# A change to a kernel

A Trainium2 kernel in raw Bass. Each change is traced through the code before it is run; then its result is given, and at the end why.

## The inputs

From the reference program:

~~~python
D_MODEL = 1024
BATCH = 1
SEQ = 256
DEPTH = 2
GRID_W = 64
CTX_LEN = 256
N_EVEN = (DEPTH + 1) // 2
N_ODD = DEPTH // 2
EPS = 1e-6
ROPE_BASE = 10000.0
BLOCK = 128
F_GROUPS = 4
F_GROUP_DIM = 128
F_WIDTH = F_GROUPS * F_GROUP_DIM
MLA_HEADS = 8
MLA_NOPE = 64
MLA_ROPE = 32
MLA_V = 64
MLA_Q_RANK = 384
MLA_KV_RANK = 256
MLA_WIDTH = MLA_HEADS * MLA_V
MLA_SCALE = 1.0 / math.sqrt(MLA_NOPE + MLA_ROPE)
EVEN_SPLITS = (F_WIDTH, F_WIDTH, MLA_Q_RANK, MLA_KV_RANK, MLA_ROPE, MLA_WIDTH)
EVEN_IN = sum(EVEN_SPLITS)
KV_COL0 = 2 * F_WIDTH + MLA_Q_RANK
KV_COL1 = KV_COL0 + MLA_KV_RANK + MLA_ROPE
EVEN_OUT = F_WIDTH + MLA_WIDTH
GQA_HEADS = 16
GQA_KV_HEADS = 4
GQA_GROUP = GQA_HEADS // GQA_KV_HEADS
GQA_HEAD_DIM = 64
WINDOW = 128
GQA_Q = GQA_HEADS * GQA_HEAD_DIM
GQA_KV = GQA_KV_HEADS * GQA_HEAD_DIM
GQA_WIDTH = GQA_Q
GQA_SCALE = 1.0 / math.sqrt(GQA_HEAD_DIM)
ODD_SPLITS = (GQA_Q, GQA_KV, GQA_KV, GQA_WIDTH)
ODD_IN = sum(ODD_SPLITS)
HEAD_DIM = 64
N_BRANCH = 4
def setup_inputs(seed=0):
    out = dict(first_inputs(seed))
    for name, value in second_inputs(seed + 1).items():
        if name != "x":
            out[name + "_2"] = value
    return out
def setup_inputs(seed=0):
    import zlib
    import numpy as np
    out = dict(_drawn_inputs(seed))
    spreads = {}
    factors = {'ctx': 3.235,
     'b_mod': 4.642,
     'norm_g': 8.0,
     'e_q_norm': 8.0,
     'e_w_qb': 4.067,
     'e_kv_norm': 8.0,
     'o_sink': 8.0,
     'b_ada_2': 3.238,
     'pool_scale_2': 24.47,
     'b_up_2': 8.0}
    for name, (base, spread) in spreads.items():
        noise = np.random.default_rng([zlib.crc32(name.encode()), seed]).standard_normal(out[name].shape)
        drawn = base * np.exp(spread * noise) if base else spread * noise
        out[name] = __import__('jax').numpy.asarray(drawn.astype(out[name].dtype))
    for name, factor in factors.items():
        out[name] = (out[name] * factor).astype(out[name].dtype)
    return out
~~~

## The kernel

This version passes the check below. Parts that the changes do not touch are left out, as marked.

~~~python
from contextlib import ExitStack
import concourse.bass as bass
from concourse import mybir
F32 = mybir.dt.float32
F32R = mybir.dt.float32r
I32 = mybir.dt.int32
ALU = mybir.AluOpType
ACT = mybir.ActivationFunctionType
AX_X = mybir.AxisListType.X
P = 128
D = 1024
KD = D // P
N = 256
TC = N // P
TALL = 2 * TC
COLS = 512
FW, QR, KVR, ROPE = 512, 384, 256, 32
MH, NOPE = 8, 64
MHD = NOPE + ROPE
GH, GKV, HD = 16, 4, 64
GPAIRS = GH // 2
# ... lines 22 to 28 left out
RMS_EPS, LN_EPS = 1e-6, 1e-5
# ... lines 30 to 38 left out
V_C, V_CC, V_C2, V_NG, V_QN, V_KN, V_BM, V_N = 0, 8, 16, 24, 40, 43, 45, 61
# ... lines 40 to 62 left out
FIRST_MODS = [("shift0", 2, False), ("scale0", 2, False), ("shift1", 2, False),
              ("scale1", 2, False), ("gate0", 2, True), ("gate1", 1, True),
              ("next shift", 1, False), ("next scale", 1, False)]
PE_MODS = 2
START_ORDER = [(c, 2 * h + q) for h in range(2) for c in range(PE_MODS) for q in range(2)]
LAYER_MODS = [("g1", 1, True), ("sh2", 1, False), ("sc2", 1, False), ("g2", 1, True),
              ("next shift", 1, False), ("next scale", 1, False)]
def mod_jobs(mods, c, group):
    _, streams, rows = mods[c]
    if not rows:
        return [(("mod", c), group)]
    return [(("mod", c, v, h), group) for v in range(streams) for h in range(2)]
def first_jobs():
    lo, hi, last = (0, 1, 2, 3), (4, 5, 6, 7), (7,)
    jobs = [(("vec",), last)]
    for h in range(2):
        jobs += [(("mod rows", c, h), lo) for c in range(PE_MODS)]
        jobs += [(("xT", k), lo) for k in range(4 * h, 4 * h + 4)]
        jobs += [(("mod", c, h), (5 + c,)) for c in range(PE_MODS)]
# ... lines 82 to 94 stand in the diff
    for h in range(MH):
        jobs += [(("qT", h), (0, 1)), (("kT", h), (2, 3))]
    for h in range(MH + 2):
        if h < MH:
            jobs += [(("S", h, i), (0, 1)) for i in range(3)]
        if 1 <= h <= MH:
# ... lines 101 to 103 left out
        if h == 3:
            jobs += mod_jobs(FIRST_MODS, 4, last)
    jobs += [(("eout", h, t), lo) for h in range(2) for t in range(TALL)]
    jobs += mod_jobs(FIRST_MODS, 5, last)
    jobs += [(("oxT", k), lo) for k in range(KD)]
    jobs += [(("oq", h, t), hi) for h in range(2) for t in range(TC)]
    jobs += [(("okv", t), lo) for t in range(TALL)] + [(("og", m), hi) for m in range(4)]
    jobs += [(("oqT", i), lo) for i in range(4)] + [(("okT", g), lo) for g in range(GKV)]
# ... lines 112 to 122 left out
def layer_jobs():
    lo, hi = (0, 1, 2, 3), (4, 5, 6, 7)
    jobs = [(("xT", i), lo) for i in range(4)] + [(("cols",), (7,))]
# ... lines 126 to 153 left out
def place_jobs(jobs):
    turn, held, place = {}, [0] * 8, {}
    for name, group in jobs:
        n = turn.get(group, 0)
        turn[group] = n + 1
# ... lines 159 to 165 left out
COUNTS = {
    "dve_order": (0, 0), "act_order": (0, 0), "pool_order": (0, 0),
    "xn_ready": (2 * TALL, 2 * TC), "acc_used": (len(FIRST_MODS), len(LAYER_MODS)),
    "tanh_done": (12, 0), "q_lat": (4 + 4, 0), "kpe_ready": (1 + 2, 0), "okv_act": (2, 0),
    "even_high": (len(EVEN_SPLIT), 0), "even_low": (len(EVEN_SPLIT), 0), "even_free": (len(EVEN_SPLIT), 0),
# ... lines 171 to 180 stand in the diff
        self.layer = layer
        self.place = FIRST_PLACE if layer is None else LAYER_PLACE
        self.mods = FIRST_MODS if layer is None else LAYER_MODS
        self.slabs = FIRST_SLABS if layer is None else LAYER_SLABS
        self.splits = FIRST_SPLIT if layer is None else SPLIT_SLABS
    def of(self, before, per, n):
        return n if self.layer is None else self.layer * per + (before + n)
    def at(self, name, n):
        return self.of(*COUNTS[name], n)
# ... lines 190 to 192 left out
    def slab(self, name):
        n = self.slabs.index(name)
        if self.layer is None:
# ... lines 196 to 204 left out
    def biases(self, c):
        def count(mods, n):
            first = c % 2 + (PE_MODS if mods is FIRST_MODS else 0)
            return sum(m[1] for m in mods[first:n:2])
        return self.of(count(FIRST_MODS, len(FIRST_MODS)), count(LAYER_MODS, len(LAYER_MODS)),
                       count(self.mods, c + 1))
class Order:
    def __init__(self, eng, sem):
        self.eng, self.sem, self.n, self.start, self.sec = eng, sem, 0, 0, None
    def section(self, sec, per=0):
        self.sec, self.per = sec, per
        self.start, self.n = self.start + self.n, 0
    def link(self, ins):
        self.n += 1
        ins.then_inc(self.sem, 1)
# ... lines 220 to 226 stand in the diff
        def sb(name, shape, dt=F32, where=ctx):
            return where.enter_context(nc.sbuf_tensor(name, shape, dt))
# ... lines 229 to 239 left out
        vcol = sb("vector_columns", [P, V_N])
        ccol = sb("silu_c_columns", [P, 24])
        ctanh = sb("silu_c_tanh", [P, 24])
        mcol = sb("modulation_columns", [P, 2, 2 * KD])
        mcol2 = sb("modulation_columns_2", [P, 2, KD])
        grow1 = sb("gate_row", [P, D])
        stat = sb("statistics", [P, TALL, 12])
# ... lines 247 to 252 stand in the diff
        masks = sb("rounded_masks", [P, 3, P], F32R)
# ... lines 254 to 308 left out
        xn_o = sb("odd_xn", [P, TALL, D], where=odd)
# ... lines 310 to 323 left out
        oprob = sb("odd_prob", [P, 2, 2, TC, 2 * N], where=odd)
# ... lines 325 to 333 left out
        xn = sb("xn", [P, TC, D], where=hyb)
# ... lines 335 to 338 left out
        merged = sb("mergedT", [P, KD, N], where=hyb)
# ... lines 340 to 388 left out
        S = {name: sem(name) for name in COUNTS}
# ... lines 390 to 438 left out
        def mod_source(sec, c):
            name = sec.mods[c][0]
            if sec.layer is None and c < 6:
                n, at = int(name[-1]), D * ("shift", "scale", "gate").index(name[:-1])
                return t["w_mod"][n], t["b_mod"][n], at
            at = {"next shift": 0, "next scale": 1, "g1": 2, "sh2": 3, "sc2": 4, "g2": 5}[name]
# ... lines 445 to 451 left out
        def _(sp):
# ... lines 453 to 459 left out
            sp.dma_start(vrow[0:V_NG, 0:P][V_C:V_CC], t["c"].rearrange("o (k p) -> (o k) p", p=P)).then_inc(vecs_in, 16)
            sp.dma_start(vrow[V_CC:V_C2, 0:P], t["c_ctx"].rearrange("(k p) -> k p", p=P)).then_inc(vecs_in, 16)
            sp.dma_start(vrow[V_C2:V_NG, 0:P], t["c_2"].rearrange("o (k p) -> (o k) p", p=P)).then_inc(vecs_in, 16)
            sp.dma_start(vrow[V_NG:V_QN, 0:P], t["norm_g"].rearrange("l (k p) -> (l k) p", p=P)).then_inc(vecs_in, 16)
            sp.dma_start(vrow[V_QN:V_KN, 0:P], t["e_q_norm"].rearrange("o (k p) -> (o k) p", p=P)).then_inc(vecs_in, 16)
            sp.dma_start(vrow[V_KN:V_BM, 0:P], t["e_kv_norm"].rearrange("o (k p) -> (o k) p", p=P)).then_inc(vecs_in, 16)
            sp.dma_start(vrow[V_BM:V_N, 0:P], t["b_mod"][0, 0:PE_MODS * D].rearrange("(k p) -> k p", p=P)).then_inc(vecs_in, 16)
# ... lines 467 to 480 left out
        def _(pool):
# ... lines 482 to 485 left out
            def mod_start(sec, c):
                b = c % 2
                if sec.layer is not None or c >= PE_MODS + 2:
                    pool.wait_ge(S["acc_used"], sec.at("acc_used", c - 1))
                take_wait(0)
                w, bias, c0 = mod_source(sec, c)
                for v in range(sec.mods[c][1] if sec.layer is not None or c >= PE_MODS else 0):
                    order.link(pool.memset(acc[v][:, b, :], 0.0))
                    take_wait(1)
                    pool.dma_start(acc[v][0:1, b, :], bias[c0:c0 + D].unsqueeze(0)).then_inc(acc_init[b], 16)
            def mod_chunks(sec, c, *chunks):
                w, _, c0 = mod_source(sec, c)
                for q in chunks or range(4):
                    slot, before = sec.chunk(c, q)
                    if sec.layer is not None or before > 0:
                        pool.wait_ge(m_free[slot], before)
                    take_wait(2 + q)
                    col = c0 + COLS * (q // 2)
                    pool.dma_start(mring[:, slot, :].rearrange("p (k n) -> p k n", k=4),
                                   w.rearrange("(k p) n -> p k n", p=P)[:, 4 * (q % 2):4 * (q % 2) + 4, col:col + COLS]
                                   ).then_inc(m_full[slot], 16)
            def mod_part(sec, c):
                mod_start(sec, c)
                mod_chunks(sec, c)
            sec = Section()
            order.section(sec)
            for n, (c, q) in enumerate(START_ORDER):
                w, _, c0 = mod_source(sec, c)
                col = c0 + COLS * (q // 2)
                pool.dma_start(startw[n].rearrange("p (k n) -> p k n", k=4),
# ... lines 516 to 523 stand in the diff
                order.section(sec, POOL_LINKS)
                def add_terms(j, i):
                    n = 2 * (j - 2) + i
                    m = 4 * (j % 2) + 2 * i
                    b, done_ = sec.bank(("prod", j, i), 1)
                    pool.wait_ge(free[b], done_)
# ... lines 530 to 535 stand in the diff
                mod_chunks(sec, 2, 0, 1)
                for j in range(2, 8):
                    for i in range(2):
                        add_terms(j, i)
                    if j == 3:
                        mod_chunks(sec, 2, 2, 3)
                        mod_start(sec, 3)
                        mod_chunks(sec, 3, 0)
                    if j == 4:
# ... lines 545 to 552 stand in the diff
            sec = Section()
            def start(job):
                b, before = sec.bank(job, 0)
                if sec.layer is not None or before > 0:
                    pe.wait_ge(free[b], before)
                return bank[b]
            owed, last = [], [None, True]
            def track(ins):
                if owed and not last[1]:
                    last[0].then_inc(owed.pop(0), 1)
                last[0], last[1] = ins, False
# ... lines 564 to 566 left out
            def signal(ins, sem):
                assert ins is last[0]
# ... lines 569 to 573 left out
            def done(ins, job):
                signal(ins, full[sec.bank(job, 0)[0]])
# ... lines 576 to 578 left out
            def pay_owed(job):
                copied(job)
                o = bank[sec.bank(job, 0)[0]]
                while owed:
                    product(o[:, 0:1], ones, ones[:, 0:1], start=True, stop=True)
                    last[0].then_inc(owed.pop(0), 1)
# ... lines 585 to 618 left out
            def reduce_part(c):
                _, streams, rows = sec.mods[c]
                slot, before = sec.chunk(c, 3)
                pe.wait_ge(m_free[slot], before + 1)
                if rows:
                    for v in range(streams):
                        for h in range(2):
                            o = start(("mod", c, v, h))
                            ins = product(o[:, :], ones, acc[v][:, c % 2, COLS * h:COLS * h + COLS],
                                            start=True, stop=True)
                            done(ins, ("mod", c, v, h))
                else:
                    o = start(("mod", c))
                    for v in range(streams):
                        for k in range(KD):
                            ins = product(o[:, v * KD + k:v * KD + k + 1], acc[v][:, c % 2, P * k:P * k + P],
                                            ones[:, 0:1], start=True, stop=True)
                    done(ins, ("mod", c))
                signal(ins, S["acc_used"])
# ... lines 638 to 666 left out
            def turn(o, src, n, rows=P):
                return track(pe.transpose(o, src, ident[0:rows, 0:rows]))
# ... lines 669 to 672 left out
            def turn_x(name, src, ks, n0):
                pe.wait_ge(S["xn_ready"], sec.at("xn_ready", n0))
# ... lines 675 to 679 left out
            for half in range(2):
# ... lines 681 to 696 left out
                for c in range(PE_MODS):
                    o = start(("mod", c, half))
                    copied(("mod rows", c, half))
                    for k in range(4):
                        ins = turn(o[:, 2 * k:2 * k + 2], modrow[:, c, COLS * half + P * k:COLS * half + P * k + P], P,
                                   rows=2)
                    done(ins, ("mod", c, half))
# ... lines 704 to 711 left out
            features_out(both("fin"), [("fin", m) for m in range(4)], h_e, 2 * N, 1, wait=h_e_ready)
            features_out(both("fgate"), [("fgate", m) for m in range(4)], h_e, 2 * N, 1)
# ... lines 714 to 720 stand in the diff
                    copied(("fin", g))
                    for h in range(2):
# ... lines 723 to 727 left out
                        done(ins, ("f1", g, h))
                if g > 0:
# ... lines 730 to 732 left out
                    for s in range(2):
                        for i in range(TC):
                            for part in range(2):
                                seq = KE_SEQ + (2 * i + part) * N
                                ins = product(o[:, N * s:N * s + N],
                                                dft1[:, (g - 1) % 2, TC * s + i, P * part:P * part + P],
# ... lines 739 to 744 stand in the diff
            for name, n, src in (("qaT", 3, qn), ("kvaT", 2, kvn)):
                for k in range(n):
                    o = start((name, k))
                    for i in range(TALL):
                        ins = turn(o[:, P * i:P * i + P], src[:, i, P * k:P * k + P], P)
                    done(ins, (name, k))
# ... lines 751 to 779 left out
            for h in range(MH + 2):
# ... lines 781 to 792 left out
                if 1 <= h <= MH:
                    a = h - 1
                    pe.wait_ge(S["p_ready"], a + 1)
# ... lines 796 to 851 left out
            for g in range(GKV):
                o = start(("okT", g))
                for i in range(TALL):
                    ins = turn(o[:, P * i:P * i + P], okr[:, i, g, :, :].rearrange("p a b -> p (a b)"), P)
                done(ins, ("okT", g))
            pe.wait_ge(S["masks_ready"], 1)
            for p in range(GPAIRS + 2):
                if p < GPAIRS:
# ... lines 860 to 867 left out
                    for j in range(2):
                        for i in range(TC):
                            o, other = tiles[i, j], P * (1 - i)
# ... lines 871 to 888 stand in the diff
                    pv = start(("OPV", a))
                    for j in range(2):
                        for i in range(2):
                            copied(("OPT", a, j, i))
                    for kb in range(TALL):
                        for j in range(2):
                            r = HD * j
                            ins = product(pv[r:r + HD, 0:N], ov[:, kb, HD * g:HD * g + HD],
# ... lines 897 to 902 stand in the diff
                copied(("OPV", g))
# ... lines 904 to 906 left out
            reduce_part(7)
            pay_owed(("mod", 7))
            with pe.Fori(0, LAYERS) as l:
# ... lines 910 to 912 left out
                def u_split(n):
                    def wait(k):
                        if k % 2 == 0:
                            pe.wait_ge(S["u_ready"], sec.at("u_ready", 4 * n + k // 2 + 1))
                    return wait
                def turn_xn(name, n0):
                    pe.wait_ge(S["xn_ready"], sec.at("xn_ready", n0))
# ... lines 920 to 980 left out
                pe.wait_ge(S["rotated"], sec.at("rotated", 2))
# ... lines 982 to 988 left out
                def gate_tile(j):
# ... lines 990 to 992 left out
                    if n == 1:
                        pe.wait_ge(S["conv_ready"], sec.at("conv_ready", 1))
# ... lines 995 to 1006 left out
                for g in range(8):
                    if g < 4:
# ... lines 1009 to 1011 left out
                        tiles = [start(("S", g, j)) for j in range(2)]
# ... lines 1013 to 1018 left out
                        if g == 2:
                            pe.wait_ge(S["forget_ready"], sec.at("forget_ready", 1))
                            pe.wait_ge(S["sel_ready"], sec.at("sel_ready", 1))
# ... lines 1022 to 1047 left out
                    if g < 4:
                        for j in range(2):
                            pe.wait_ge(S["p_ready"], sec.at("p_ready", 2 * g + j + 1))
# ... lines 1051 to 1061 left out
                for j in range(9):
# ... lines 1063 to 1069 left out
                    if j >= 1:
                        d = j - 1
                        pe.wait_ge(S["hdn_ready"], sec.at("hdn_ready", d + 1))
# ... lines 1073 to 1088 left out
        def _(act):
# ... lines 1090 to 1109 left out
            def high(*names):
                for name in names:
                    for h in range(2):
# ... lines 1113 to 1115 left out
                        if sec.layer is not None or n >= SSLOTS:
                            act.wait_ge(S["split_free"], sec.at("split_free", n + 1 - SSLOTS))
# ... lines 1118 to 1122 left out
            act.activation(ctanh[:, :], vcol[:, 0:24], ACT.Tanh, scale=0.5).then_inc(S["ctanh_done"], 1)
            def modulate(name, dst, parts):
                for c in parts:
                    copied(("mod", c))
                for k in range(KD):
# ... lines 1128 to 1130 left out
                    for v in range(2):
                        ins = act.activation(dst(k)[:, N * v:N * v + N], o[:, N * v:N * v + N], ACT.Identity,
                                             bias=mcol[:, 0, v * KD + k:v * KD + k + 1],
                                             scale=mcol[:, 1, v * KD + k:v * KD + k + 1])
                    release(ins, (name, k))
            def tanh_tile(job, last_but_one, dst):
# ... lines 1137 to 1139 left out
                act.activation(dst, o[:, :], ACT.Tanh, scale=0.5).then_inc(S["tanh_done"], 1)
# ... lines 1141 to 1158 left out
            for h in range(2):
# ... lines 1160 to 1165 left out
                for k in range(4 * h, 4 * h + 4):
                    copied(("xT", k))
                    for v in range(2):
                        w = whole_e[:, k, N * v:N * v + N]
                        ins = act.activation(w, w, ACT.Identity, bias=mcol[:, 0, v * KD + k:v * KD + k + 1],
                                             scale=mcol[:, 1, v * KD + k:v * KD + k + 1])
                    ins.then_inc(S["h_whole"], 1)
            high_e("fgate", 0)
            act.wait_ge(S["h_ready"], KD)
# ... lines 1175 to 1191 left out
                tanh_tile(("mgate", m), ("mgate", m - 2) if m >= 2 else ("fgate", m + 2), tanh_e[:, m % 2, :])
# ... lines 1193 to 1255 left out
            for p in range(GPAIRS + 1):
                b = p % 2
                for j in range(2):
                    if p < GPAIRS:
                        h = 2 * p + j
                        act.wait_ge(S["max_ready"], 3 * MH + h + 1)
# ... lines 1262 to 1277 left out
            with act.Fori(0, LAYERS) as l:
# ... lines 1279 to 1281 left out
                act.wait_ge(S["x_out"], sec.at("x_out", 0))
# ... lines 1283 to 1319 left out
                act.wait_ge(S["cols_ready"], sec.at("cols_ready", 1))
# ... lines 1321 to 1342 left out
                act.activation(minus[:, :, :], selh[:, :, 0:P], ACT.Copy, scale=-1.0).then_inc(S["sel_ready"], 1)
                act.activation(forget[:, 3, :], forget[:, 2, :], ACT.Ln, bias=1.0).then_inc(S["forget_act"], 1)
# ... lines 1345 to 1359 left out
                for g in range(8):
                    if g < 4:
                        for j in range(2):
                            o = ready(("S", g, j))
                            act.wait_ge(S["max_ready"], sec.at("max_ready", 2 * g + j + 1))
# ... lines 1365 to 1378 left out
                act.wait_ge(S["norm1"], sec.at("norm1", 1))
# ... lines 1380 to 1398 left out
        def _(dve):
# ... lines 1400 to 1412 left out
            def gemv(c, q):
                b = c % 2
                _, streams, _ = sec.mods[c]
                slot, before = sec.chunk(c, q)
                dve.wait_ge(m_full[slot], before * 16 + 16)
                if q == 0:
                    dve.wait_ge(acc_init[b], sec.biases(c) * 16)
                first_block = sec.layer is None and c < 6
                w = mring[:, slot, :].rearrange("p (k n) -> p k n", k=4)
                for k in range(4):
                    for v in range(streams):
                        a = acc[v][:, b, COLS * (q // 2):COLS * (q // 2) + COLS]
                        col = (V_C + 8 * v if first_block else V_C2) + 4 * (q % 2) + k
                        ins = dve.scalar_tensor_tensor(out=a, in0=w[:, k, :], scalar=ccol[:, col:col + 1], in1=a,
                                                       op0=ALU.mult, op1=ALU.add)
                        if k == 3 and v == streams - 1:
                            ins.then_inc(m_free[slot], 1)
# ... lines 1430 to 1443 stand in the diff
                for _ in range(3):
                    link(dve.tensor_tensor(s, g, g, ALU.mult))
                    link(dve.scalar_tensor_tensor(out=s, in0=s, scalar=-0.5, in1=v, op0=ALU.mult, op1=ALU.mult))
# ... lines 1447 to 1452 stand in the diff
                link(ins)
# ... lines 1454 to 1464 stand in the diff
                    else:
                        ins = dve.tensor_scalar(dst[:, i, :], x[:, i, :], mv[:, i, 0:1], y[:, i:i + 1],
                                                ALU.subtract, ALU.mult)
                    ins.then_inc(S["xn_ready"], 1)
            def mod_columns(c, dst, scale, gains=None):
                _, streams, _ = sec.mods[c]
                o = ready(("mod", c))
                for v in range(streams):
                    src, d = o[:, KD * v:KD * v + KD], dst[:, scale, KD * v:KD * v + KD]
                    if not scale:
                        ins = dve.tensor_copy(d, src)
                    elif gains is None:
                        ins = dve.tensor_scalar(d, src, 1.0, None, ALU.add)
                    else:
                        ins = dve.scalar_tensor_tensor(out=d, in0=src, scalar=1.0, in1=gains, op0=ALU.add,
                                                       op1=ALU.mult)
                release(ins, ("mod", c))
# ... lines 1482 to 1523 left out
            def normalise(blocks, h):
                for i, p in enumerate(blocks):
                    ins = dve.tensor_scalar(p, p, rsum[:, h % 2, i:i + 1], None, ALU.mult)
                ins.then_inc(S["p_ready"], 1)
# ... lines 1528 to 1534 left out
            def low(name, *parts):
                for h in parts or range(2):
                    slot, _ = sec.slab((name, h))
                    n, s = sec.split((name, h))
                    dve.wait_ge(S["high_ready"], sec.at("high_ready", n + 1))
                    _, kn, cols = w_slab(name, h, 0)
                    hi, lo = (whigh_o, wlow_o) if sec.layer is None else (whigh, wlow)
# ... lines 1542 to 1548 left out
            dve.wait_ge(S["ctanh_done"], 1)
# ... lines 1550 to 1568 left out
            for q in range(2):
                gemv(2, q)
            low_e("fgate", 1)
            for q in range(2, 4):
                gemv(2, q)
            low_e("qa", 0)
            for m in range(4):
                gated_tile(("fgate", m), m, eyT[:, m, :], tanh_e[:, m % 2, :])
# ... lines 1577 to 1590 stand in the diff
                        dve.tensor_copy(kpe[:, i, 0, :], o[:, KVR:KVR + ROPE])
                    ins = dve.tensor_scalar(dst[:, i, :], o[:, 0:width], y[:, i:i + 1], None, ALU.mult)
# ... lines 1593 to 1610 stand in the diff
                src = kpe[:, i, 0, :].rearrange("p (h s n) -> p h s n", h=1, s=2)
                ps = [kpe[:, i, 1 + s, :].rearrange("p (h s n) -> p h s n", h=1, s=2) for s in range(2)]
                link(rotate(src, src, cos16[:, i, :], sin16[:, i, :], 1, 16, ps))
            for h in range(2):
                for i in range(TC):
                    o = ready(("qb", h, i))[:, 0:4 * MHD].rearrange("p (h n) -> p h n", h=4)
                    dst = qrow[:, i, 4 * h:4 * h + 4, :]
                    dve.tensor_copy(dst[:, :, 0:NOPE], o[:, :, 0:NOPE])
                    ps = [qrot[:, s, :].rearrange("p (h s n) -> p h s n", h=4, s=2) for s in range(2)]
                    ins = rotate(dst[:, :, NOPE:MHD].rearrange("p h (s n) -> p h s n", s=2),
# ... lines 1621 to 1634 left out
            for h in range(MH + 2):
# ... lines 1636 to 1639 left out
                    dve.tensor_reduce(negmax[:, b, 2:4], ready(("S", h, 2))[:, :].rearrange("p (i n) -> p i n", i=2),
                                      AX_X, ALU.max, negate=True).then_inc(S["max_ready"], 1)
# ... lines 1642 to 1647 left out
                if 1 <= h <= MH:
# ... lines 1649 to 1658 left out
            for q in range(4):
                gemv(6, q)
            for v in range(2):
                copied(("mod", 4, v, 1))
            for h in range(2):
# ... lines 1664 to 1670 stand in the diff
                link(dve.tensor_copy(hhigh_o[:, k, :], whole_o(k)))
                dve.tensor_tensor(hlow_o[:, k, :], whole_o(k), hhigh_o[:, k, :].bitcast(F32), ALU.subtract
# ... lines 1673 to 1705 left out
            for p in range(GPAIRS + 2):
# ... lines 1707 to 1721 left out
                if p < GPAIRS:
                    for j in range(2):
# ... lines 1724 to 1730 left out
                        ins.then_inc(S["p_ready"], 1)
# ... lines 1732 to 1737 left out
            for q in range(4):
                gemv(7, q)
            copied(("mod", 5, 0, 1))
            for h in range(2):
                for i in range(TC):
                    last = add_output(h, i, ("oout", h, i), grow1, otmp[:, i % 2, :], i)
            link(last)
            mod_columns(7, mcol, 1)
# ... lines 1746 to 1752 stand in the diff
                                               op0=ALU.mult, op1=ALU.mult)
# ... lines 1754 to 1762 left out
            link(dve.tensor_scalar(rotary[:, 1, :], rotary[:, 0, :], 1.0 / (2.0 * 3.141592653589793), ROUND,
                                   ALU.mult, ALU.add))
            link(dve.tensor_scalar(rotary[:, 1, :], rotary[:, 1, :], ROUND, None, ALU.subtract))
            for part in (TWO_PI_1, TWO_PI_2, TWO_PI_3):
                src = 0 if part == TWO_PI_1 else 2
                link(dve.scalar_tensor_tensor(out=rotary[:, 2, :], in0=rotary[:, 1, :], scalar=-part,
                                              in1=rotary[:, src, :], op0=ALU.mult, op1=ALU.add))
# ... lines 1770 to 1772 left out
            dve.tensor_scalar(rotary[:, 3, :], rotary[:, 3, :], -1.0, 1.5707963267948966, ALU.mult, ALU.add
# ... lines 1774 to 1777 left out
            with dve.Fori(0, LAYERS) as l:
                sec = Section(l)
                order.section(sec, DVE_LINKS)
                def split_u(i):
# ... lines 1782 to 1788 stand in the diff
                    split_u(i)
# ... lines 1790 to 1798 left out
                def add_rows(job, dst, b0, nt, n):
                    o = ready(job)
                    ins = dve.tensor_tensor(dst, o[:, 0:nt * n].rearrange("p (t n) -> p t n", t=nt),
                                            brow[:, b0:b0 + n // BW, :].rearrange("p b n -> p (b n)").unsqueeze(1)
                                            .broadcast_to([P, nt, n]), ALU.add)
# ... lines 1804 to 1817 left out
                dve.tensor_tensor(yT[:, 1, :, :], cb, cc[:, :, :], ALU.mult).then_inc(S["conv_ready"], 1)
                low("in3")
                gemv(0, 0)
                for i in range(TC):
# ... lines 1822 to 1827 left out
                    ins.then_inc(S["rotated"], 1)
                    dve.wait_ge(S["rotated"], sec.at("rotated", i + 1))
# ... lines 1830 to 1840 left out
                dve.wait_ge(S["forget_act"], sec.at("forget_act", 1))
# ... lines 1842 to 1847 left out
                dve.tensor_tensor(cum[:, 1, :], forget[:, 2, :], cum[:, 0, :].bitcast(F32), ALU.subtract
                                  ).then_inc(S["forget_ready"], 1)
# ... lines 1850 to 1858 left out
                def gate_products(j):
                    for i in range(2):
# ... lines 1861 to 1864 left out
                        if j < 2:
                            dst = merged[:, m:m + 2, :].rearrange("p m n -> p (m n)")
                        else:
                            dst = term[:, i, :]
                            if j > 2:
                                dve.wait_ge(S["merged"], sec.at("merged", n - 5))
# ... lines 1871 to 1897 left out
                for i in range(4):
                    dve.wait_ge(S["merged"], sec.at("merged", 8 + i + 1))
                    split_u(i)
                low("o1")
                def residual(jobs, rows_in, signal):
                    for a in range(2):
                        if jobs == "o" and a == 1:
                            low("up0", 0)
                        for b in range(2):
# ... lines 1907 to 1910 left out
                            ins = dve.tensor_tensor(xn[:, i, cols], o[:, :], grow1[:, cols], ALU.mult)
                            release(ins, job)
                            copied(job)
                            ins = dve.scalar_tensor_tensor(out=x[:, i, cols], in0=x[:, i, cols], scalar=ALPHA,
                                                           in1=xn[:, i, cols], op0=ALU.mult, op1=ALU.add)
                            if h == 1:
                                link(ins)
                                last = statistics(i, [x[:, i, 0:COLS], x[:, i, COLS:D]])
                    link(last)
                    dve.wait_ge(ln_in, rows_in)
# ... lines 1921 to 1927 stand in the diff
                    ins.then_inc(S[signal], 1)
# ... lines 1929 to 1935 stand in the diff
                low("up0", 1)
                for j in range(8):
                    gemv(4 + j // 4, j % 4)
                    low(f"down{j - 1}" if j > 0 else "up1")
                    copied(("up", j, 1))
                    hid, hi, lo = (v[:, j % 2, :, :] for v in (hdn, hhigh, hlow))
                    link(dve.tensor_tensor(hid, hid, hid, ALU.mult))
                    link(dve.tensor_copy(hi, hid))
                    dve.tensor_tensor(lo, hid, hi.bitcast(F32), ALU.subtract).then_inc(S["hdn_ready"], 1)
                    if j > 0:
                        low(f"up{j + 1}" if j < 7 else "down7")
                    if j == 6:
                        mod_columns(4, mcol, 0)
                mod_columns(5, mcol, 1)
# ... lines 1950 to 1952 left out
def tables():
# ... lines 1954 to 1962 left out
    def chunks(a):
# ... lines 1964 to 2005 left out
~~~

## The check

Each version is built for the chip and then run in the instruction-level simulator with its race detector on. The run must end, and the outputs must be finite and agree with the reference within bounds. A version can fail by a data race, a semaphore race, a deadlock, NaN or inf, wrong values, a read of memory that it has not written, or a refusal by the build. The simulator fills memory that was never written with NaN and refuses most reads of bytes that still belong to an earlier tile. The race detector takes semaphore waits and drains, with what follows from them, as order. Queue order serves between TensorE's matmuls and transposes, except in the row-tile case below; on another engine it does not order a compute instruction's write after an earlier compute instruction's read, whatever the distance. It also counts as data races, when nothing orders them, two engines on one PSUM bank and 32-partition quadrant, reads included; two matmuls from different row tiles of one tiling mode into one bank and quadrant; and two Pool instructions in which different Q7 cores both read or both write the same 16 partitions, the cores being counted from each operand's start partition. A wait on an engine's compute instruction covers its earlier compute instructions. Most reads of SBUF or PSUM bytes last written under another tensor's name are refused, padding included.

## Change 1, to the kernel above

~~~diff
--- before.py
+++ after.py
@@ -82,13 +82,12 @@
     jobs += [(("fin", m), hi) for m in range(4)] + [(("fgate", m), lo) for m in range(4)]
     jobs += mod_jobs(FIRST_MODS, 2, lo)
     jobs += [(("qa", t), hi) for t in range(TALL)] + [(("kva", t), lo) for t in range(TALL)]
-    jobs += mod_jobs(FIRST_MODS, 3, last)
     for g in range(5):
         if g < 4:
             jobs += [(("f1", g, h), (4, 5)) for h in range(2)]
         if g > 0:
             jobs += [(("f2", g - 1), (6,))]
-    jobs += [(("mgate", m), lo) for m in range(4)]
+    jobs += [(("mgate", m), lo) for m in range(4)] + mod_jobs(FIRST_MODS, 3, last)
     jobs += [(("qaT", k), (4, 5)) for k in range(3)] + [(("kvaT", k), (4, 5)) for k in range(2)]
     jobs += [(("qb", h, t), lo) for h in range(2) for t in range(TALL)]
     jobs += [(("kvb", t, h), (6, 7)) for t in range(TALL) for h in range(2)]
@@ -171,10 +170,10 @@
     "h_ready": (KD, 0), "h_whole": (KD, 0),
     "max_ready": (3 * MH + GH, 8), "exp_done": (GH, 0), "p_ready": (MH + GH, 8),
     "x_out": (1, 1), "cols_ready": (0, 1), "angles_ready": (1, 0), "rotary_ready": (1, 0),
-    "ctanh_done": (1, 0), "rotated": (0, 2), "forget_act": (0, 1), "forget_ready": (0, 1),
+    "exponent_ready": (1, 0), "ctanh_done": (1, 0), "rotated": (0, 2), "forget_act": (0, 1), "forget_ready": (0, 1),
     "masks_ready": (1, 0), "silu_ready": (1, 0), "split_free": (len(FIRST_SPLIT), len(SPLIT_SLABS)),
     "high_ready": (len(FIRST_SPLIT), len(SPLIT_SLABS)), "u_ready": (KD, 12),
-    "conv_ready": (0, 1), "merged": (0, 12), "sel_ready": (0, 1), "norm1": (0, 1), "hdn_ready": (0, 8),
+    "var_ready": (4, 4), "root_ready": (4, 4), "conv_ready": (0, 1), "merged": (0, 12), "sel_ready": (0, 1), "norm1": (0, 1), "hdn_ready": (0, 8),
 }
 class Section:
     def __init__(self, layer=None):
@@ -220,7 +219,7 @@
         self.eng.wait_ge(self.sem, self.sec.of(self.start, self.per, self.n))
     def end_layer(self, layer_body=True):
         assert self.n == self.per, f"{self.sem}: {self.n} links in a layer, not {self.per}"
-DVE_LINKS, ACT_LINKS, POOL_LINKS = 182, 1, 6
+DVE_LINKS, ACT_LINKS, POOL_LINKS = 134, 1, 6
 def program(nc, t, out):
     ctx = ExitStack()
     with ctx:
@@ -247,6 +246,7 @@
         mv = sb("mean_variance", [P, TALL, 2])
         nwt = sb("newton", [P, 4, TALL])
         nwi = sb("newton_bits", [P, 2, TALL], I32)
+        root = sb("inverse_roots", [P, 2, TALL])
         negmax = sb("negated_maxima", [P, 2, TALL])
         esum = sb("exp_sums", [P, 2, TALL])
         rsum = sb("reciprocal_sums", [P, 2, TALL])
@@ -516,8 +516,24 @@
                                w.rearrange("(k p) n -> p k n", p=P)[:, 4 * (q % 2):4 * (q % 2) + 4, col:col + COLS]
                                ).then_inc(s_full[n], 16)
             pool.wait_ge(s_full[6], 16)
-            for c in range(PE_MODS, len(FIRST_MODS)):
-                mod_part(sec, c)
+            pool.memset(root[:, 1, :], -0.5).then_inc(S["exponent_ready"], 1)
+            pool.wait_ge(S["exponent_ready"], 1)
+            def inverse_root(m, n):
+                pool.wait_ge(S["var_ready"], sec.at("var_ready", m))
+                pool.tensor_tensor(root[:, 0, 0:n], nwt[:, 0, 0:n], root[:, 1, 0:n], ALU.pow
+                                   ).then_inc(S["root_ready"], 1)
+            mod_part(sec, 2)
+            mod_start(sec, 3)
+            mod_chunks(sec, 3, 0, 1)
+            inverse_root(1, TALL)
+            inverse_root(2, TALL)
+            mod_chunks(sec, 3, 2, 3)
+            mod_part(sec, 4)
+            mod_part(sec, 5)
+            mod_part(sec, 6)
+            inverse_root(3, TALL)
+            mod_part(sec, 7)
+            inverse_root(4, TC)
             with pool.Fori(0, LAYERS) as l:
                 sec = Section(l)
                 sec.next_layer = l * 0 + (LAYERS - 1)
@@ -530,6 +546,7 @@
                     pool.tensor_tensor(merged[:, m:m + 2, :], merged[:, m:m + 2, :],
                                        term[:, i, :].rearrange("p (m n) -> p m n", m=2), ALU.add
                                        ).then_inc(S["merged"], 1)
+                inverse_root(1, TC)
                 mod_part(sec, 0)
                 mod_part(sec, 1)
                 mod_start(sec, 2)
@@ -545,8 +562,13 @@
                         mod_chunks(sec, 3, 1)
                     if j == 5:
                         mod_chunks(sec, 3, 2, 3)
-                mod_part(sec, 4)
+                mod_start(sec, 4)
+                mod_chunks(sec, 4, 0, 1)
+                inverse_root(2, TC)
+                inverse_root(3, TC)
+                mod_chunks(sec, 4, 2, 3)
                 mod_part(sec, 5)
+                inverse_root(4, TC)
                 order.end_layer()
         @block.tensor
         def _(pe):
@@ -714,7 +736,6 @@
             reduce_part(2)
             tokens_out(both("qa"), [("qa", i) for i in range(TALL)], h_e_tokens, QR)
             tokens_out(both("kva"), [("kva", i) for i in range(TALL)], h_e_tokens, KVR + ROPE)
-            reduce_part(3)
             pe.wait_ge(kE_in, 16)
             for g in range(5):
                 if g < 4:
@@ -739,6 +760,7 @@
                                                 kE[:, seq:seq + N], start=(i + part == 0), stop=(i + part == 2))
                     done(ins, ("f2", g - 1))
             features_out(both("mgate"), [("mgate", m) for m in range(4)], h_e, 2 * N, 1)
+            reduce_part(3)
             for i in range(TALL):
                 copied(("qa", i))
                 copied(("kva", i))
@@ -871,18 +893,6 @@
                             ins = product(o[:, other:other + P], masks[:, 0, :], masks[:, 1 + i, :],
                                             start=False, stop=True, skip_group_check=True)
                             done(ins, ("OS", p, i, j))
-                if 1 <= p <= GPAIRS:
-                    a = p - 1
-                    for j in range(2):
-                        pe.wait_ge(S["p_ready"], MH + 2 * a + j + 1)
-                        for i in range(2):
-                            o = start(("OPT", a, j, i))
-                            for n in range(2):
-                                for q in range(TC):
-                                    c = P * (2 * i + n)
-                                    ins = turn(o[:, N * n + P * q:N * n + P * q + P],
-                                               oprob[:, a % 2, j, q, c:c + P], P)
-                            done(ins, ("OPT", a, j, i))
                 if p >= 2:
                     a = p - 2
                     g = a // 2
@@ -897,6 +907,18 @@
                                             oprobT[:, a % 2, j, kb // 2, N * (kb % 2):N * (kb % 2) + N],
                                             start=(kb == 0), stop=(kb == 3))
                     done(ins, ("OPV", a))
+                if 1 <= p <= GPAIRS:
+                    a = p - 1
+                    for j in range(2):
+                        pe.wait_ge(S["p_ready"], MH + 2 * a + j + 1)
+                        for i in range(2):
+                            o = start(("OPT", a, j, i))
+                            for n in range(2):
+                                for q in range(TC):
+                                    c = P * (2 * i + n)
+                                    ins = turn(o[:, N * n + P * q:N * n + P * q + P],
+                                               oprob[:, a % 2, j, q, c:c + P], P)
+                            done(ins, ("OPT", a, j, i))
                 if p == 0:
                     reduce_part(6)
             for g in range(8):
@@ -1430,14 +1452,11 @@
                             dve.wait_ge(m_free[slot], before + 1)
                         elif v == streams - 1:
                             link(ins)
-            def rsqrt(n, mean_square, scale=1.0, eps=RMS_EPS):
+            def newton(n):
                 v, y, s, _ = (nwt[:, i, 0:n] for i in range(4))
-                if mean_square:
-                    link(dve.tensor_tensor(v, mv[:, 0:n, 0], mv[:, 0:n, 0], ALU.mult))
-                    link(dve.scalar_tensor_tensor(out=v, in0=mv[:, 0:n, 1], scalar=eps, in1=v,
-                                                  op0=ALU.add, op1=ALU.add))
-                else:
-                    link(dve.tensor_scalar(v, mv[:, 0:n, 1], eps, None, ALU.add))
+                link(dve.tensor_tensor(v, mv[:, 0:n, 0], mv[:, 0:n, 0], ALU.mult))
+                link(dve.scalar_tensor_tensor(out=v, in0=mv[:, 0:n, 1], scalar=RMS_EPS, in1=v,
+                                              op0=ALU.add, op1=ALU.add))
                 link(dve.tensor_scalar(nwi[:, 0, 0:n], v.bitcast(I32), 1, None, ALU.logical_shift_right))
                 link(dve.tensor_scalar(nwi[:, 1, 0:n], nwi[:, 0, 0:n], -1.0, float(RSQRT_BITS), ALU.mult, ALU.add))
                 g = nwi[:, 1, 0:n].bitcast(F32)
@@ -1447,6 +1466,17 @@
                     link(dve.scalar_tensor_tensor(out=y, in0=s, scalar=1.5, in1=g, op0=ALU.add, op1=ALU.mult))
                     g = y
                 return y
+            def rsqrt(m, n, mean_square, eps=RMS_EPS):
+                v = nwt[:, 0, 0:n]
+                if mean_square:
+                    link(dve.tensor_tensor(v, mv[:, 0:n, 0], mv[:, 0:n, 0], ALU.mult))
+                    ins = dve.scalar_tensor_tensor(out=v, in0=mv[:, 0:n, 1], scalar=eps, in1=v,
+                                                   op0=ALU.add, op1=ALU.add)
+                else:
+                    ins = dve.tensor_scalar(v, mv[:, 0:n, 1], eps, None, ALU.add)
+                ins.then_inc(S["var_ready"], 1)
+                dve.wait_ge(S["root_ready"], sec.at("root_ready", m))
+                return root[:, 0, 0:n]
             def statistics(i, parts):
                 for j, p in enumerate(parts):
                     ins = dve.bn_stats(stat[:, i, 6 * j:6 * j + 6], p)
@@ -1454,11 +1484,11 @@
                 if sec.layer is not None:
                     dve.memset(idle[:, 8 + i:9 + i], 0.0)
                 return dve.bn_aggr(mv[:, i, :], stat[:, i, 0:6 * len(parts)])
-            def norm_x(dst, chunks, mean_square, eps):
+            def norm_x(dst, chunks, mean_square, eps, m=None):
                 for i in range(chunks):
                     ins = statistics(i, [x[:, i, 0:COLS], x[:, i, COLS:D]])
                 link(ins)
-                y = rsqrt(chunks, mean_square, eps=eps)
+                y = newton(chunks) if m is None else rsqrt(m, chunks, mean_square, eps)
                 for i in range(chunks):
                     if mean_square:
                         ins = dve.tensor_scalar(dst[:, i, :], x[:, i, :], y[:, i:i + 1], None, ALU.mult)
@@ -1577,14 +1607,12 @@
             low_e("qa", 1)
             mod_columns(2, mcol, 0)
             low_e("kva", 0)
-            gemv(3, 0)
             low_e("kva", 1)
-            gemv(3, 1)
             for job, dst, width in (("qa", qn, QR), ("kva", kvn, KVR)):
                 for i in range(TALL):
                     ins = statistics(i, [ready((job, i))[:, 0:width]])
                 link(ins)
-                y = rsqrt(TALL, True)
+                y = rsqrt(1 if job == "qa" else 2, TALL, True)
                 for i in range(TALL):
                     o = bank[sec.bank((job, i), 0)[0]]
                     if job == "kva":
@@ -1593,18 +1621,17 @@
                     release(ins, (job, i))
                 if job == "qa":
                     low_e("mgate", 0)
-                    gemv(3, 2)
-                    gemv(3, 3)
             low_e("mgate", 1)
-            mod_columns(3, mcol, 1, vcol[:, V_NG + KD:V_NG + 2 * KD])
-            gemv(4, 0)
             for g in range(4):
+                gemv(3, g)
                 o = ready(("f2", g))
                 ins = dve.scalar_tensor_tensor(out=eyT[:, g, :], in0=o[:, :], scalar=0.5, in1=eyT[:, g, :],
                                                op0=ALU.mult, op1=ALU.mult)
                 release(ins, ("f2", g))
             for m in range(4):
                 gated_tile(("mgate", m), 4 + m, eyT[:, 4 + m, :], tanh_e[:, m % 2, :])
+            gemv(4, 0)
+            mod_columns(3, mcol, 1, vcol[:, V_NG + KD:V_NG + 2 * KD])
             gemv(4, 1)
             cos16, sin16 = rope_t[:, :, 0:16], rope_t[:, :, 16:32]
             for i in range(TC):
@@ -1664,7 +1691,7 @@
                 for i in range(TALL):
                     last = add_output(h, i, ("eout", h, i), grow_e[i // TC], etmp[:, i % 2, :], i)
             link(last)
-            norm_x(xn_o, TALL, True, RMS_EPS)
+            norm_x(xn_o, TALL, True, RMS_EPS, 3)
             low("oq0", 0)
             for k in range(KD):
                 copied(("oxT", k))
@@ -1746,7 +1773,7 @@
             for i in range(TC):
                 ins = statistics(i, [x[:, i, 0:COLS], x[:, i, COLS:D]])
             link(ins)
-            y = rsqrt(TC, True)
+            y = rsqrt(4, TC, True)
             dve.wait_ge(fing_in, 16)
             for i in range(TC):
                 ins = dve.scalar_tensor_tensor(out=x[:, i, :], in0=x[:, i, :], scalar=y[:, i:i + 1], in1=fing,
@@ -1782,7 +1809,7 @@
                     src, hi, lo = (v[:, 2 * i:2 * i + 2, :] for v in (whole, uhigh, ulow))
                     link(dve.tensor_copy(hi, src))
                     dve.tensor_tensor(lo, src, hi.bitcast(F32), ALU.subtract).then_inc(S["u_ready"], 1)
-                norm_x(xn, TC, False, LN_EPS)
+                norm_x(xn, TC, False, LN_EPS, 1)
                 low("in0", 0)
                 for i in range(4):
                     copied(("xT", i))
@@ -1921,7 +1948,7 @@
                     for i in range(TC):
                         ins = dve.scalar_tensor_tensor(out=x[:, i, :], in0=x[:, i, :], scalar=mv[:, i, 0:1],
                                                        in1=lnrow[:, 0, :], op0=ALU.subtract, op1=ALU.mult)
-                    y = rsqrt(TC, False, eps=LN_EPS)
+                    y = rsqrt(2 if jobs == "o" else 4, TC, False, eps=LN_EPS)
                     for i in range(TC):
                         ins = dve.scalar_tensor_tensor(out=x[:, i, :], in0=x[:, i, :], scalar=y[:, i:i + 1],
                                                        in1=lnrow[:, 1, :], op0=ALU.mult, op1=ALU.add)
@@ -1929,7 +1956,7 @@
                     dve.wait_ge(S[signal], sec.at(signal, 1))
                 copied(("mod", 0, 0, 1))
                 residual("o", l * 64 + 32, "norm1")
-                norm_x(xn, TC, False, LN_EPS)
+                norm_x(xn, TC, False, LN_EPS, 3)
                 for i in range(4):
                     copied(("x2T", i))
                     split_u(i)
~~~

### Trace

**Step 1. Hunks in order.**
- Job list: `mod_jobs(FIRST_MODS, 3, last)` moves from before the f1/f2 jobs to after mgate (bank 7).
- `COUNTS`: adds `exponent_ready (1,0)`, `var_ready (4,4)`, `root_ready (4,4)`.
- `DVE_LINKS` goes from 182 to 134.
- New SBUF tensor `root` [P, 2, TALL], 32 bytes a partition.
- Pool: memset of `root[:, 1, :]`, `inverse_root`, and the mod prefetches split around it in both sections.
- PE: `reduce_part(3)` moves behind mgate; OPV is issued before OPT.
- DVE: the old `rsqrt` becomes `newton`; the new `rsqrt` hands the variance to Pool. `gemv(3, ...)`, `gemv(4, 0)` and `mod_columns(3)` move; the callers pass index m.

**Step 2. Link count.** The old layer-body `rsqrt` has one link for v (mean_square is False), two for the bits, and three in each of three trips: 1 + 2 + 9 = 12. A layer calls it four times (two `norm_x`, two `residual`), so 48 links go, and 182 - 48 = 134. The new `rsqrt` with mean_square False links nothing. On Pool the links are the `mod_start` memsets: six layer mods of one stream each, still 6. Both assertions in `end_layer` hold.

**Step 3. Semaphore indices.** First section on DVE: qa gives 1, kva 2, `norm_x(xn_o, ..., 3)` 3, the final norm 4. Pool there calls 1, 2, 3, 4, with n = 4, 4, 4, 2, which match TALL, TALL, TALL, TC. In a layer, `at` gives `layer*4 + 4 + m`: layer 0 waits for 5 to 8, layer 1 for 9 to 12. DVE's order there is `norm_x` 1, `residual("o")` 2, `norm_x` 3, the other residual 4; Pool's calls have the same order. DVE alone raises `var_ready` and Pool alone raises `root_ready`, one step per exchange. DVE cannot raise the next `var_ready` before `root_ready` is met, so no two increments can answer one wait.

**Step 4. Bytes of the new exchange.** Pool writes `root[:, 1, :] = -0.5` on all four columns and waits on `exponent_ready` before any pow, so the exponent is written and landed. `nwt[:, 0, 0:n]` is written by the DVE instruction carrying `var_ready`. With mean_square True the earlier `tensor_tensor` into v is linked before it is read. Can Pool overwrite `root[:, 0]` while DVE still reads the previous roots? The kva pow waits for `var_ready` 2, and that DVE instruction stands behind the qa scalings that read the roots, so the wait covers them. Can DVE rewrite `nwt[:, 0]` under Pool's read? The preceding `root_ready` wait on DVE closes that.

**Step 5. Orders that the removed links supplied.** In `residual`, the first loop writes `x[:, i, :]` and the second reads it. The twelve links between them are gone. The variance instruction follows the first loop on DVE, its `var_ready` covers that loop, Pool waits on it, and DVE waits on Pool's `root_ready`; the chain orders x. The same chain puts the reads of `mv` by the variance before a later `bn_aggr`. In the qa/kva loop, qa's `mv` reads lie before qa's `root_ready`, and kva's statistics come after it. The `stat` reads are closed by `link(ins)` in front of each `rsqrt`.

**Step 6. Operands.** All three pow operands are in SBUF, so the PSUM ban on GpSimd is not touched. Each starts at partition 0 over 128 partitions, so core k keeps its own 16 partitions in both the memset and the pow. The Trainium skill does not say which ALU ops GpSimd's tensor_tensor takes; nothing printed refuses pow. Its inputs are a variance or a mean square, plus a positive eps, so the power -0.5 stays finite. The result is the inverse root that Newton approximated.

**Step 7. Deadlock, first section.** Does Pool stand before `inverse_root(1)` on something that comes after qa's norm? `mod_part(2)` and chunks 3,0 and 3,1 need at most slots freed by `gemv(2, ...)`, which DVE issues before qa; `mod_start(3)` skips the acc_used wait because 3 < PE_MODS + 2 = 4. Chunks 3,2 and 3,3 follow root 2, and `gemv(3, g)` now comes after kva, in the f2 loop. Had `gemv(3, 2)` stayed between qa and kva it would have waited on a chunk behind `inverse_root(2)`; the move removes that.

`mod_part(4)` waits for acc_used 3, from `reduce_part(2)`, ahead of qa on PE. `mod_part(5)` waits for acc_used 4, from `reduce_part(3)`. That signal may be owed to the following qaT turns, which need only the finished qa and kva copies. `mod_part(6)` precedes root 3, and `gemv(6, q)` precedes that norm on DVE, so nothing extra is demanded. `mod_part(7)` may need acc_used paid by an oxT turn that waits for xn_o; root 3 is already ahead of it. `gemv(7, q)` precedes `rsqrt(4)`.

**Step 8. PE move of reduce_part(3).** It waits for `gemv(3, 3)`, which runs before DVE takes f2 tile 3, while PE has already issued f2 and mgate. DVE's `mod_columns(3)` comes after the mgate tiles, whose products PE issues first. Bank 7 passes from the qa tiles to mod 3 to kvb in both the list and the issue order, and f2 uses only bank 6. `mcol[:, 1]` is overwritten later than before, after the h_whole uses.

**Step 9. Deadlock, layer.** `inverse_root(1)` is Pool's first step; DVE's first work is `norm_x`, with no new prefetch needed. Before `inverse_root(2)` Pool needs acc_used 3 of the layer, from `reduce_part(2)`. From `residual("o")` to the end of the up loop, the printed DVE lines call `mod_columns` only for 4 and 5, so columns 1 and 2 are taken earlier and PE must have issued that reduction. Its exact place among PE's left-out lines, and so when an owed increment is paid, is not shown. Chunks 4,2 and 4,3 come after root 3, and `gemv(4, 0)` is also after that norm. `mod_part(5)` before root 4 is needed by `gemv(5, ...)` anyway, which precedes the last residual.

**Step 10. OPV before OPT.** At p = 2, PE issues OS(2), OPV(0), OPT(1). OPV(0) waits for `copied(("OPT", 0, j, i))`, whose products were issued at p = 1. OPV(0) reads `oprobT` half 0 and the copies of OPT(1) fill half 1. At p = 9 only OPV(7) runs. The odd job lines are left out, so whether OPT and OPV share a bank is not shown; with separate groups the swap alters no count.

**Step 11. Weighing.** No printed line yields a fault. Among the places that lean on unseen lines are the OPT/OPV banks and the layer's `reduce_part(2)`. The riskiest new access is Pool's overwrite of `root[:, 0]` against DVE's earlier scalar reads, closed by `pool.wait_ge(S["var_ready"], sec.at("var_ready", m))`. The forecast is a pass.

Verdict before the run: it passes the check (chance of passing: 81 in 100).

### Result

The version passed the check. It also gave the right result on a Trainium2 chip.

## Why change 1 passed

A near version deadlocked:

~~~text
DeadlockException: Deadlock detected!
simulate(): machine quiescent with 10 timeline(s) still parked — deadlock:
  Core 0: PL waits for DVE, DVE waits for PL.
  The program has branches, so an instruction said to be still to come may never run.
  Core 0: PL is stuck at I-671 (TensorTensor, kernel.py:523): var_ready (Sem182) is 2 and must be >= 3. DVE I-8732 (TensorScalarPtr, kernel.py:1475) would add 1, but comes 40 instructions after I-8661, where DVE is stuck; 5 more instructions would add to it.
[cut]
~~~

From that version to this one:

~~~diff
--- before.py
+++ after.py
@@ -531,8 +531,6 @@
             mod_part(sec, 4)
             mod_part(sec, 5)
-            mod_start(sec, 6)
-            mod_chunks(sec, 6, 0, 1)
+            mod_part(sec, 6)
             inverse_root(3, TALL)
-            mod_chunks(sec, 6, 2, 3)
             mod_part(sec, 7)
             inverse_root(4, TC)
~~~

The place most likely to break is the position of `inverse_root(3, TALL)` on Pool's queue among the weight prefetches for modulation 6. Pool, as its lines are written, issues in order and stops at `pool.wait_ge(S["var_ready"], sec.at("var_ready", m))`. Any prefetch that DVE needs before raising that count must therefore stand ahead of it.

DVE runs `gemv(6, q)` for q 0 to 3, then the eout outputs, then `norm_x(xn_o, TALL, True, RMS_EPS, 3)`. Each `gemv` waits on `m_full[slot]`. The passing version puts the whole `mod_part(sec, 6)`, all four chunks, before the root.

The near version held `mod_chunks(sec, 6, 2, 3)` behind it. Pool then waits for `var_ready` 3, and DVE waits for chunk 6,2, which Pool has yet to start. The message shows Pool stuck at I-671 with `var_ready` at 2 and 3 needed, and I-8732, which would raise it, 40 instructions after I-8661, where DVE is stuck. That I-8661 is the wait in `gemv(6, 2)` is likely; the printed message does not name it.

The same split is safe for modulation 3, because every `gemv(3, g)` now follows both the qa and kva norms. In the layer, `gemv(4, ...)` follows both roots that split modulation 4. The deciding rule comes from the code's queue order and waits.

The trace in hindsight. The forecast was right. Step 7 decided it: `mod_part(6)` stands before root 3 and `gemv(6, q)` before that norm, the exact order the near version broke. Step 5 has a wrong name: in `residual` the link in front of `rsqrt` is `link(last)`, not `link(ins)`, and the order it gives is the same. The recount agrees: 12 links per call, 48 removed, 134 left; `var_ready` 1 to 4, then 5 to 8 in layer 0.

Step 7's "at most slots freed" rested on the left-out `sec.chunk`, step 9 on the unseen place of the layer's `reduce_part(2)`, and step 10 on the left-out OPT and OPV jobs. The passing run settles these doubts for this version in the simulator. The right result on the chip settles that GpSimd ran `pow` here, which step 6 left open.

To carry over. When a compute step that waits on another engine is placed in a queue that also issues weight loads, list every load that engine consumes before its signal, and check that each one is issued ahead of the wait.
